# A change to a kernel

A Trainium2 kernel in raw Bass. Each change is traced through the code before it is run; then its result is given, and at the end why.

## The inputs

From the reference program:

~~~python
D_MODEL = 1024
BATCH = 1
SEQ = 1024
DEPTH = 1
EPS = 1e-6
RWKV_HEADS = 8
RWKV_HEAD_DIM = 64
D_RWKV = RWKV_HEADS * RWKV_HEAD_DIM
DECAY_LORA = 64
AAA_LORA = 64
GATE_LORA = 128
LN_X_EPS = 64e-5
MLA_HEADS = 8
QK_NOPE_DIM = 64
QK_ROPE_DIM = 32
QK_HEAD_DIM = QK_NOPE_DIM + QK_ROPE_DIM
V_HEAD_DIM = 64
D_MLA = MLA_HEADS * V_HEAD_DIM
Q_LORA = 256
KV_LORA = 128
ROPE_THETA = 10000.0
Q_BLOCK = 128
RWKV_COLS = 3 * D_RWKV + DECAY_LORA + AAA_LORA + GATE_LORA
MLA_COLS = Q_LORA + KV_LORA + QK_ROPE_DIM
N_BRANCHES = 2
D_IN = RWKV_COLS + MLA_COLS + N_BRANCHES * D_MODEL
D_BRANCH = 512
N_GROUPS = 4
EXPERTS_PER_GROUP = 8
N_EXPERTS = N_GROUPS * EXPERTS_PER_GROUP
TOP_K = 2
D_EXPERT = 256
kernel_name = "hybrid_rwkv7_mla_hmoe_adaln_block"
~~~

The reference program's inputs, by name, type and shape:

~~~text
x: float32 [1, 1024, 1024]
c: float32 [1, 1024]
positions: int32 [1, 1024]
w_ada: float32 [1, 1024, 6144]
b_ada: float32 [1, 6144]
g_norm_mix: float32 [1, 1024]
w_in: float32 [1, 1024, 4256]
mu_shift: float32 [1, 1792]
w0: float32 [1, 512]
w_decay_up: float32 [1, 64, 512]
a0: float32 [1, 512]
w_a_up: float32 [1, 64, 512]
w_g_up: float32 [1, 128, 512]
k_k: float32 [1, 512]
k_a: float32 [1, 512]
r_k: float32 [1, 8, 64]
ln_x_w: float32 [1, 512]
ln_x_b: float32 [1, 512]
g_q_a: float32 [1, 256]
w_uq: float32 [1, 256, 768]
g_kv_a: float32 [1, 128]
w_ukv: float32 [1, 128, 1024]
q_norm: float32 [1, 96]
k_norm: float32 [1, 96]
w_branch: float32 [1, 2, 512, 1024]
w_out: float32 [1, 1024, 1024]
g_norm_ffn: float32 [1, 1024]
w_router_group: float32 [1, 1024, 4]
b_router_group: float32 [1, 4]
w_router_expert: float32 [1, 1024, 32]
b_router_expert: float32 [1, 32]
w_e_gate: float32 [1, 32, 1024, 256]
w_e_up: float32 [1, 32, 1024, 256]
w_e_down: float32 [1, 32, 256, 1024]
~~~

## The kernel

This version passes the check below. Parts that the changes do not touch are left out, as marked.

~~~python
import math
from contextlib import ExitStack, contextmanager
import numpy as np
import concourse.bass as bass
from concourse import mybir
P = 128
D = 1024
SEQ = 1024
KD = D // P
NT = SEQ // P
EPS = 1e-6
HEADS = 8
N = 64
D_RWKV = HEADS * N
CT = D_RWKV // P
# ... lines 16 to 22 left out
NE, NG, EPG, FE = 32, 4, 8, 256
B = 3
NW = 3
NBLK = 48
SURE = 2 * SEQ // P
CHUNK = 64
LEVELS = [2, 4, 8, 16, 32]
DECAY = -math.exp(-0.5)
f32r = mybir.dt.float32r
f32 = mybir.dt.float32
i32 = mybir.dt.int32
u32 = mybir.dt.uint32
ALU = mybir.AluOpType
ACT = mybir.ActivationFunctionType
# ... lines 37 to 43 stand in the diff
    _at += _w
NCONST = _at
# ... lines 46 to 60 stand in the diff
    put("ones", 1.0)
    put("keep", np.broadcast_to(t % CHUNK != 0, (P, P)))
    put("freq", (10000.0 ** (-(np.arange(0, ROPE, 2) / ROPE)))[None, :])
    put("iota", np.arange(NBLK + 1)[None, :])
    put("id64", s % N == t[:, :N])
    put("thr", (np.arange(8) * P)[None, :])
    return c
PCOL = {}
_at = 0
for _name, _w in (("mu", RT), ("w0", CT), ("a0", CT), ("k_k", CT), ("k_a", CT), ("r_k", CT), ("ln_w", CT), ("ln_b", CT)):
    PCOL[_name] = (_at, _at + _w)
    _at += _w
NPCOL = _at
def lay_out(inputs):
    a = {n: np.asarray(v) for n, v in inputs.items()}
    o = dict(a)
    cols = [a[n].reshape(-1, P).T for n in
            ("mu_shift", "w0", "a0", "k_k", "k_a", "r_k", "ln_x_w", "ln_x_b")]
    o["pcol"] = np.concatenate(cols, 1)
# ... lines 80 to 86 left out
    o["w_router"] = np.concatenate([a["w_router_group"][0], a["w_router_expert"][0]], 1)\
        .reshape(KD, P, NG + NE).transpose(1, 0, 2)
    o["b_router"] = np.concatenate([a["b_router_group"], a["b_router_expert"]], 1)
    o["qk_gain"] = np.concatenate([a["q_norm"], a["k_norm"]], 1)
# ... lines 91 to 112 left out
def build(nc, x, c, w_ada, b_ada, g_norm_mix, g_norm_ffn, w_decay_up, w_a_up, w_g_up, g_q_a, w_uq, g_kv_a,
# ... lines 114 to 124 left out
    with ctx:
        def sb(st, name, shape, dt=f32):
            return st.enter_context(nc.sbuf_tensor(name, shape, dt))
# ... lines 128 to 152 left out
        ps = ctx.enter_context(nc.psum_tensor("ps", [P, 8, 512], f32))
        cst = sb(ctx, "cst", [P, NCONST])
# ... lines 155 to 159 left out
        YTM = sb(ctx, "YTM", [P, CT, SEQ])
# ... lines 161 to 170 left out
        def C(name):
            a, b = CONST[name]
            return cst[:, a:b]
# ... lines 174 to 179 left out
        class Rows:
# ... lines 181 to 195 left out
            def replicate(self, eng):
                eng.tensor_copy(self.crep[:], csig[:].unsqueeze(2).broadcast_to([P, KD, P])).then_inc(self.rep_s, 1)
# ... lines 198 to 217 left out
        with phase() as st:
# ... lines 219 to 226 left out
            with nc.Block() as block:
                @block.sync
                def _(sp):
# ... lines 230 to 232 left out
                    for dst, src in ((brow, b_ada[:, 0:2 * D]), (gmix, g_norm_mix)):
                        sp.dma_start(dst[:], src.broadcast_to(list(dst.shape))).then_inc(b_in, 16)
                    sp.dma_start(cst[:], consts).then_inc(const_in, 16)
# ... lines 236 to 271 left out
        with phase() as st:
            hh = sb(st, "hh", [P, KD, SEQ], f32r)
# ... lines 274 to 292 left out
            with nc.Block() as block:
# ... lines 294 to 321 left out
                def _(act):
# ... lines 323 to 337 left out
                    for t in range(NT):
# ... lines 339 to 341 left out
                        for g in range(2):
                            act.wait_ge(tr, 2 * t + g + 1)
                            ks = slice(4 * g, 4 * g + 4)
# ... lines 345 to 373 left out
                def _(dve):
# ... lines 375 to 382 left out
                    for half in range(2):
# ... lines 384 to 390 left out
                        for t in range(4 * half, 4 * half + 4):
                            if t >= 2:
                                dve.wait_ge(tr, 2 * t - 2)
# ... lines 394 to 423 left out
                def _(pe):
# ... lines 425 to 435 left out
                    for t in range(NT):
# ... lines 437 to 439 left out
                        for g in range(2):
# ... lines 441 to 444 left out
                            m.then_inc(tr, 1)
# ... lines 446 to 449 left out
                    def column_tile(b):
                        for n in range(2):
                            at = slice(n * 512, (n + 1) * 512)
# ... lines 453 to 473 left out
        with phase() as st:
# ... lines 475 to 482 left out
            with nc.Block() as block:
# ... lines 484 to 536 left out
                def _(pe):
                    pe.wait_ge(up_in, 32)
                    pe.wait_ge(low, 2)
                    for c_ in range(CT):
                        for j, (w, src, done) in enumerate(((wup[0:64], Z(WA)[0:64], dec),
# ... lines 542 to 544 left out
                            for n in range(2):
                                m = nc.tensor.matmul(ps[:, 2 * j + n], w[:, c_ * P:(c_ + 1) * P],
                                                     src[:, n * 512:(n + 1) * 512], start=True, stop=True)
                            m.then_inc(up_mm, 1)
                    for c_ in range(CT):
# ... lines 550 to 554 left out
                        for n in range(2):
                            m = nc.tensor.matmul(ps[:, 6 + n], C("heads"), sq[:, c_ % 2, n * 512:(n + 1) * 512],
                                                 start=True, stop=True)
                        m.then_inc(ss_mm, 1)
                    pe.wait_ge(dec, CT)
                    pe.wait_ge(a_done, CT)
                    rows2.products(pe, 0, CH * KD)
        yrow = YTM[:].rearrange("p c (t n) -> p (c t) n", n=D_RWKV)
        with phase() as st:
            cum = sb(st, "cum", [P, CT, P])
            ex = sb(st, "ex", [P, 4, CT, P])
            nr = sb(st, "nr", [P, CT, 2, P])
            bd = sb(st, "bd", [P, CT, P])
            kd = sb(st, "kd", [P, CT, P])
# ... lines 569 to 583 stand in the diff
            def tok_rows(i, h):
# ... lines 585 to 593 stand in the diff
            NL = len(LEVELS)
# ... lines 595 to 603 stand in the diff
                    def prepare(z, zseq):
                        nc.gpsimd.tensor_copy(vst[:], z(V0)[:, :, zseq]).then_inc(sm["vst"], 1)
                        nc.gpsimd.tensor_tensor(rk[:], z(R0)[:, :, zseq], z(K0)[:, :, zseq], ALU.mult)\
                          .then_inc(sm["pmul"], 1)
                    def ahead(i):
                        n = SEQ + 1
# ... lines 610 to 616 stand in the diff
                        zseq = bass.ds(j * P + 1, P)
                        pool.wait_ge(over, j + 1)
                        wait("ex", 1)
                        nc.gpsimd.tensor_tensor(ce[:, 0], aa[:, :, seq], ex[:, 3], ALU.mult).then_inc(sm["pmul"], 1)
                        nc.gpsimd.tensor_tensor(ce[:, 1], zT[:, K0:K0 + CT, zseq], ex[:, 3], ALU.mult)\
                          .then_inc(sm["pmul"], 1)
                        wait("ex", 2)
                        for ch in range(2):
                            end = ex[:, 0, :, (ch + 1) * CHUNK - 1:(ch + 1) * CHUNK]
                            nc.gpsimd.tensor_tensor(dg[:, ch], C("id64").unsqueeze(1).broadcast_to([P, CT, N]),
# ... lines 627 to 647 stand in the diff
                        prepare(ahead, zseq)
                @block.scalar
                def _(act):
                    def exponentials():
                        nc.scalar.activation(ex[:, 2:4], ex[:, 2:4], ACT.Exp).then_inc(sm["ex"], 1)
                        nc.scalar.activation(ex[:, 0], cum[:], ACT.Exp).then_inc(sm["ex"], 1)
# ... lines 654 to 660 stand in the diff
                        nc.scalar.activation(tok[:].rearrange("p a c n -> p (a c n)"),
                                             ps[:, 1:4].rearrange("p a n -> p (a n)"), ACT.Copy).then_inc(sm["tok"], 1)
                        nc.scalar.activation(nb[:, :, 0], ps[:, 0].rearrange("p (h n) -> p h n", n=N), ACT.Copy)\
                           .then_inc(sm["nb"], 1)
                        wait("bv", 1)
                        nc.scalar.activation(nb[:, :, 1], ps[:, 6].rearrange("p (h n) -> p h n", n=N), ACT.Copy)\
                           .then_inc(sm["bv_ev"], 1)
# ... lines 668 to 680 stand in the diff
                                exponentials()
                        for c_ in range(2):
# ... lines 683 to 693 stand in the diff
                    lw_next = lw_pad[:, P:].rearrange("p (c n) -> p c n", c=CT)
                    def scans(lw_, seq):
                        for c_ in range(CT):
                            nc.vector.tensor_tensor_scan(cum[:, c_], C("keep"),
                                                         lw_[:, c_, seq], 0.0, ALU.mult, ALU.add)\
                              .then_inc(sm["cum"], 1)
                    def exponents(before):
                        nc.vector.tensor_tensor(ex[:, 2], cum[:], before, ALU.subtract).then_inc(sm["pre"], 1)
                        end = chunks(cum[:])[:, :, CHUNK - 1:CHUNK]
                        nc.vector.tensor_tensor(chunks(ex[:, 3]), end.broadcast_to([P, 2 * CT, CHUNK]),
                                                chunks(cum[:]), ALU.subtract).then_inc(sm["pre"], 1)
# ... lines 705 to 711 stand in the diff
                        zseq = bass.ds(j * P + 1, P)
                        wait("ex", 1)
                        nc.vector.scalar_tensor_tensor(nr[:, :, 0], kk[:, :, seq], -1.0, ex[:, 2], ALU.mult, ALU.mult)\
                          .then_inc(sm["mul"], 1)
                        wait("ex", 2)
                        nc.vector.tensor_tensor(nr[:, :, 1], zT[:, R0:R0 + CT, zseq], ex[:, 0], ALU.mult)\
                          .then_inc(sm["mul"], 1)
                        wait("ex", 3)
# ... lines 720 to 734 stand in the diff
                        scans(lw_next, seq)
                        wait("cum", PER["cum"] + CT)
                        exponents(lw_next[:, :, seq])
# ... lines 738 to 773 stand in the diff
                            for c_ in range(CT):
                                m = nc.tensor.transpose(ps[:, bank, c_ * P:(c_ + 1) * P], src[:, c_], C("ident"))
                            m.then_inc(sm["tr"], 1)
                        wait("vst", 1)
                        four_transposes(3, vst)
                        wait("pmul", 1)
                        for c_ in range(CT):
                            m = nc.tensor.matmul(ps[:, 4, c_ * P:(c_ + 1) * P], headrk[:, c_], rk[:, c_],
                                                 start=True, stop=True)
                        m.then_inc(sm["bon"], 1)
                        wait("mul", 1)
                        four_transposes(0, nr[:, :, 0])
                        wait("pmul", 3)
# ... lines 787 to 815 stand in the diff
                                    wait("t0_ev", g + 1)
                                else:
# ... lines 818 to 881 stand in the diff
                        wait("st_ev", 2)
                        pe.sem_inc(over, 1)
        kst.close()
        with phase() as st:
            wg = sb(st, "wg", [P, D_RWKV])
            yc = sb(st, "yc", [P, NT, D_RWKV])
            sq = sb(st, "sq4", [P, 2, D_RWKV])
            mean = sb(st, "mean", [P, NT * HEADS])
            var = sb(st, "var", [P, NT * HEADS])
            part = sb(st, "part", [P, 2, CT, P])
            yT = sb(st, "yT", [P, CT, SEQ])
            gffn = sb(st, "gffn", [1, D])
            rows4 = Rows(st, 4 * D, 4)
            wg_in, cent, sq_s, var_s, root, yn, tr, gm, aff, fin, y_out, dch = sems(
                st, "wg_in", "cent", "sq_s", "var_s", "root4", "yn", "tr4", "gm4", "aff", "fin4", "y_out4", "dch4")
            def by_head(ap):
                return ap.rearrange("p (h n) -> p h n", n=N)
            with nc.Block() as block:
# ... lines 900 to 909 left out
                def _(dve):
                    link = Chain(dve, dch)
                    for t in range(NT):
                        hs = slice(t * HEADS, (t + 1) * HEADS)
                        link(nc.vector.tensor_reduce(mean[:, hs], by_head(yrow[:, t]), AX.X, ALU.add))
# ... lines 915 to 926 left out
                    nc.vector.tensor_scalar(var[:], var[:], 1.0 / N, LN_EPS, ALU.mult, ALU.add).then_inc(var_s, 1)
                    dve.wait_ge(root, 1)
                    link(nc.vector.reciprocal(var[:], var[:]))
                    for t in range(NT + 2):
                        if t < NT:
                            hs = slice(t * HEADS, (t + 1) * HEADS)
# ... lines 933 to 954 left out
                def _(act):
# ... lines 956 to 962 left out
                    for t in range(NT):
                        act.wait_ge(tr, t + 1)
# ... lines 965 to 970 left out
                def _(pe):
# ... lines 972 to 974 left out
                    for t in range(NT):
# ... lines 976 to 982 left out
                        m.then_inc(tr, 1)
# ... lines 984 to 990 left out
        with ExitStack() as st5:
            qkT = sb(st5, "qkT", [P, QK, SEQ])
            vv = sb(st5, "vv", [P, NT, HEADS, N])
            with phase() as st:
# ... lines 995 to 1019 left out
                with nc.Block() as block:
                    @block.sync
                    def _(sp):
                        sp.dma_start(zm[:].rearrange("p t n -> p (t n)"), zm_dram).then_inc(m_in, 16)
                        sp.dma_start(posi[:], pos).then_inc(m_in, 16)
                        sp.dma_start(g_row[:].rearrange("p a n -> p (a n)"),
                                     qk_gain.broadcast_to([P, 2 * QKD])).then_inc(m_in, 16)
                        sp.dma_start(g_lat[:, 0:Q_LORA], g_q_a.broadcast_to([P, Q_LORA])).then_inc(m_in, 16)
                        sp.dma_start(g_lat[:, Q_LORA:], g_kv_a.broadcast_to([P, KV_LORA])).then_inc(m_in, 16)
# ... lines 1029 to 1032 left out
                        for a_ in range(free.shape[0]):
                            sp.dma_start(free[a_], zrow[:].unsqueeze(1).broadcast_to([P, 8, D])).then_inc(z_out, 16)
                        sp.wait_ge(z_out, 16 * free.shape[0])
                    @block.gpsimd
                    def _(pool):
# ... lines 1038 to 1044 left out
                        def rope_keys(t):
                            if t >= QB:
                                pool.wait_ge(trq, 4 * (t - QB + 1))
                            nc.gpsimd.tensor_copy(
                                qk[:, t % QB, HEADS:, N:QKD],
                                zm[:, t, Q_LORA + KV_LORA:].unsqueeze(1).broadcast_to([P, HEADS, ROPE])).then_inc(pe_ev, 1)
# ... lines 1051 to 1113 left out
                    def _(dve):
# ... lines 1115 to 1122 left out
                        for i, shift in enumerate((0.0, 0.25)):
# ... lines 1124 to 1127 left out
                            src = ang[:]
                            for part_ in two_pi_parts():
                                link(nc.vector.scalar_tensor_tensor(trig[:, i], turns[:], -part_, src,
                                                                    ALU.mult, ALU.add))
                                src = trig[:, i]
# ... lines 1133 to 1241 left out
            with phase() as st:
# ... lines 1243 to 1254 left out
                with nc.Block() as block:
                    @block.tensor
                    def _(pe):
                        def scores(n):
# ... lines 1259 to 1261 left out
                            bank = 2 * (n % 2)
# ... lines 1263 to 1267 left out
                            at = (i % 4) * P
                            o = ps[:, bank + i // 4, at:at + P]
                            nc.tensor.matmul(o, q, kT_[:, i * P:(i + 1) * P], start=True, stop=False)
                            nc.tensor.matmul(o, C("ident"), C("causal"), start=False, stop=True).then_inc(s_mm, 1)
# ... lines 1272 to 1310 left out
                    def _(act):
                        for n, (h, i) in enumerate(items):
# ... lines 1313 to 1315 left out
                            bank = 2 * (n % 2)
# ... lines 1317 to 1326 left out
                    def _(dve):
                        def peak(n):
                            h, i = items[n]
                            dve.wait_ge(s_mm, n + 1)
                            bank = 2 * (n % 2)
# ... lines 1332 to 1364 left out
        with phase() as st:
            M = alias("M", [P, 2, KD, SEQ])
            G = sb(st, "G", [P, 2, KD, SEQ])
            hs = alias("hs", [P, 2, KD, SEQ])
# ... lines 1369 to 1373 left out
            hh, hl = hs[:, 0], hs[:, 1]
# ... lines 1375 to 1378 left out
            PIECE = 2
# ... lines 1380 to 1392 left out
            with nc.Block() as block:
                @block.sync
                def _(sp):
                    def gate_weights(i, br):
                        src = w_gates[bass.ds(i + br * KD, 1)].rearrange("a p k n -> (a p) (k n)")
                        sp.dma_start(wraw[:, br], src).then_inc(w_in[br], 16)
                    def branch_weights(i, b):
                        src = w_br[bass.ds(i, 1)].rearrange("a p b k n -> (a p) (b k n)")
                        sp.dma_start(wraw[:, b], src).then_inc(w_in[b], 16)
                    gate_weights(0, 0)
                    for j in range(KD // PIECE):
                        rows = slice(PIECE * j, PIECE * (j + 1))
# ... lines 1405 to 1424 left out
                def _(pe):
                    def gate_tile(i, br, first):
# ... lines 1427 to 1429 left out
                        for k in range(KD):
# ... lines 1431 to 1433 left out
                            for n in range(2):
                                at = slice(n * 512, (n + 1) * 512)
# ... lines 1436 to 1443 left out
                    def branch_tile(i, b, first):
                        pe.wait_ge(w_lo, 2 * i + (b + 1 + N_GATES))
                        for br, mov in enumerate(((yh, yl), (vh, v_lo7))):
# ... lines 1447 to 1452 left out
                            for n in range(2):
                                at = slice(n * 512, (n + 1) * 512)
# ... lines 1455 to 1465 left out
                    for t in range(NT):
                        if t >= 4:
                            pe.wait_ge(o_ev, t - 3)
                        rows = slice(t * P, (t + 1) * P)
                        for k in range(KD):
# ... lines 1471 to 1473 left out
                            for n in range(2):
                                at = slice(n * 512, (n + 1) * 512)
# ... lines 1476 to 1479 left out
                def _(act):
# ... lines 1481 to 1484 left out
                    for j in range(KD // PIECE):
                        rows = slice(PIECE * j, PIECE * (j + 1))
# ... lines 1487 to 1505 left out
                    def merged(i):
                        act.wait_ge(m_add, i + 1)
                        src, dst = (g[:, bass.ds(i, 1)].rearrange("p a n -> p (a n)") for g in (G[:, 0], mh))
# ... lines 1509 to 1524 left out
                def _(dve):
# ... lines 1526 to 1529 left out
                    for j in range(KD // PIECE):
                        rows = slice(PIECE * j, PIECE * (j + 1))
# ... lines 1532 to 1584 left out
        with phase() as st:
# ... lines 1586 to 1601 left out
            both = sb(st, "both", [P, NT, NE])
# ... lines 1603 to 1609 left out
            mods, ssq, msq, root, h2_s, h2_mid, tr, tr_ev, lmm, lg_s, dch, ge, gx, mm8, z_s, plc, tb_s, x1_out = sems(
# ... lines 1611 to 1614 left out
            with nc.Block() as block:
# ... lines 1616 to 1664 left out
                def _(dve):
# ... lines 1666 to 1688 left out
                    G, E = lg[:, :, 0:NG], lg[:, :, NG:]
# ... lines 1690 to 1774 left out
                    nc.tensor.matmul(ps[:, 6, 0:NT * NE], C("before"), sel, start=True, stop=True)
                    nc.tensor.matmul(ps[:, 7, 0:NT * NE], C("ones"), sel, start=True, stop=True).then_inc(mm8, 1)
        xst.close()
        with phase() as st:
# ... lines 1779 to 1788 left out
            gt_in, xt_s, xt_ev, gmm, sg_s, hid_mid, hid_s, ht, ht_ev, dmm, y_ev, stored, listed = sems(
# ... lines 1790 to 1842 left out
                                last = nc.tensor.transpose(ps[:, g, j * P:(j + 1) * P], rows[:, 4 * g + j], C("ident"))
# ... lines 1844 to 1850 left out
                            last = nc.tensor.transpose(ps[:, 4, k * P:(k + 1) * P], hrows[:, k], C("ident"))
# ... lines 1852 to 1963 left out
            rows = sb(st, "rows", [P, 2 * NT, D])
# ... lines 1965 to 2009 left out
~~~

## The check

Each version is built for the chip and then run in the instruction-level simulator with its race detector on. The run must end, and the outputs must be finite and agree with the reference within bounds. A version can fail by a data race, a semaphore race, a deadlock, NaN or inf, wrong values, a read of memory that it has not written, or a refusal by the build. The simulator fills memory that was never written with NaN and refuses most reads of bytes that still belong to an earlier tile.

## Change 1, to the kernel above

~~~diff
--- before.py
+++ after.py
@@ -37,7 +37,7 @@
 AX = mybir.AxisListType
 CONST = {}
 _at = 0
-for _name, _w in (("ident", P), ("mask4", 4 * P), ("up1", P), ("offt", len(LEVELS) * P), ("causal", P),
+for _name, _w in (("ident", P), ("mask4", 4 * CHUNK), ("up1", CHUNK), ("offt", len(LEVELS) * CHUNK), ("causal", P),
                   ("heads", P), ("before", P), ("ones", P), ("keep", P), ("freq", 16), ("iota", NBLK + 1),
                   ("thr", 8), ("id64", N)):
     CONST[_name] = (_at, _at + _w)
@@ -46,15 +46,14 @@
 def const_table():
     c = np.zeros((P, NCONST), np.float32)
     s, t = np.arange(P)[:, None], np.arange(P)[None, :]
-    same = s // CHUNK == t // CHUNK
     def put(name, v):
         a, b = CONST[name]
         c[:, a:b] = v
     put("ident", s == t)
-    before, upto = (s < t) & same, (s <= t) & same
-    put("mask4", np.concatenate([before, upto, before, upto], 1))
-    put("up1", (s // 2 == t // 2) & (s < t))
-    put("offt", np.concatenate([(s // (2 * b) == t // (2 * b)) & (s // b < t // b) for b in LEVELS], 1))
+    sc, tc = s % CHUNK, t[:, :CHUNK]
+    put("mask4", np.concatenate([sc < tc, sc <= tc, sc < tc, sc <= tc], 1))
+    put("up1", (sc // 2 == tc // 2) & (sc < tc))
+    put("offt", np.concatenate([(sc // (2 * b) == tc // (2 * b)) & (sc // b < tc // b) for b in LEVELS], 1))
     put("causal", np.where(t <= s, 0.0, -1e30))
     put("heads", s // N == t // N)
     put("before", s < t)
@@ -569,15 +568,15 @@
             ce = sb(st, "ce", [P, 2, CT, P])
             tok = sb(st, "tok", [P, 3, CT, P])
             nb = sb(st, "nb", [P, HEADS, 2, N])
-            mats = sb(st, "mats", [P, HEADS, 4, P])
-            off = sb(st, "off", [P, 2, 4, P])
-            xx = ce[:].rearrange("p a c n -> p (a c) n")
-            tt = sb(st, "tt", [P, HEADS, 2, P])
+            mats = sb(st, "mats", [P, HEADS, 4, CHUNK])
+            off = sb(st, "off", [P, 2, 4, CHUNK])
+            xx = ce[:, 0].rearrange("p c (h n) -> p (c h) n", n=CHUNK)
+            tt = sb(st, "tt", [P, HEADS, 2, CHUNK])
             wu = sb(st, "wu", [P, HEADS, 2, N])
             pt = sb(st, "pt", [P, CT, P])
-            mt = sb(st, "mt", [P, 2, CT, P])
+            mt = sb(st, "mt", [P, 2, CT, N])
             rk = sb(st, "rk", [P, CT, P])
-            S = sb(st, "S", [P, 2, CT, P])
+            S = sb(st, "S", [P, 2, CT, N])
             headrk = zT[:, WA, 0:CT * P].rearrange("p (c n) -> p c n", c=CT)
             dg = zT[:, WA, 512:1024].rearrange("p (h c n) -> p h c n", c=CT, h=2)
             vst = sb(st, "vst", [P, CT, P])
@@ -585,9 +584,9 @@
                 return tok[:, i, h // 2, 64 * (h % 2):64 * (h % 2) + 64]
             def v_rows(h):
                 return tok_rows(2, h)
-            PER = dict(cum=4, pre=2, ex=3, vst=1, mul=4, pmul=3, tr=4, tok=1, nb=1, pair=8, pair_ev=8, t0=4, t0_mm=2,
+            PER = dict(cum=4, pre=2, ex=3, vst=1, mul=4, pmul=3, tr=4, tok=1, nb=1, pair=4, pair_ev=4, t0=4, t0_mm=2,
                        t0_ev=2, off=10, x=10, x_ev=10, t=10, t_ev=10, bv=1, bv_ev=1, wu=2, wu_ev=2, pt=1, pt_ev=1,
-                       mr=1, mt_ev=2, dg=2, st=2, st_ev=2, y=1, y_ev=1, bon=1, bon_ev=1)
+                       mr=1, mt_ev=1, dg=2, st=2, st_ev=2, y=1, y_ev=1, bon=1, bon_ev=1)
             sm = {n: sem(st, "r_" + n) for n in PER}
             init = sem(st, "r_init")
             over = sem(st, "r_over")
@@ -595,9 +594,15 @@
             assert PER["off"] == 2 * NL
             def head(h):
                 return h // 2, slice(64 * (h % 2), 64 * (h % 2) + 64)
+            def chunks_first(ap):
+                return ap.rearrange("p c (h n) -> p h c n", n=CHUNK)
             def chunks(ap):
                 return ap.rearrange("p c (h n) -> p (c h) n", n=CHUNK)
             XB, DB = (0, 3), (1, 4)
+            PAIR = ((5, 6), (7, 4))
+            YB = (3, 6)
+            CHROWS = (slice(0, CHUNK), slice(CHUNK, P))
+            by_parity = mats[:].rearrange("p (c two) k n -> p two c (k n)", two=2)
             with nc.Block() as block:
                 @block.gpsimd
                 def _(pool):
@@ -610,7 +615,7 @@
                         return zT[:].rearrange("p a n -> p (a n)")[:, i * n + P:(i + CT) * n + P]\
                             .rearrange("p (a n) -> p a n", n=n)
                     prepare(lambda i: zT[:, i:i + CT], slice(1, P + 1))
-                    with pool.Fori(0, NT) as j:
+                    for j in range(NT):
                         def wait(name, n):
                             pool.wait_ge(sm[name], j * PER[name] + n)
                         seq = bass.ds(j * P, P)
@@ -627,21 +632,22 @@
                                                     end.broadcast_to([P, CT, N]), ALU.mult).then_inc(sm["dg"], 1)
                         for g in range(2):
                             hs = slice(4 * g, 4 * g + 4)
-                            wait("pair_ev", 4 * g + 4)
+                            wait("pair_ev", 2 * g + 2)
                             nc.gpsimd.tensor_tensor(tt[:, hs, 1], mats[:, hs, 0],
-                                                    C("up1").unsqueeze(1).broadcast_to([P, 4, P]), ALU.mult)\
+                                                    C("up1").unsqueeze(1).broadcast_to([P, 4, CHUNK]), ALU.mult)\
                               .then_inc(sm["t0"], 1)
                             wait("t0", 2 * g + 1)
                             nc.gpsimd.tensor_tensor(tt[:, hs, 1], tt[:, hs, 1],
-                                                    C("ident").unsqueeze(1).broadcast_to([P, 4, P]), ALU.add)\
+                                                    C("id64").unsqueeze(1).broadcast_to([P, 4, CHUNK]), ALU.add)\
                               .then_inc(sm["t0"], 1)
                         for l in range(NL):
-                            a = CONST["offt"][0] + l * P
+                            a = CONST["offt"][0] + l * CHUNK
                             for g in range(2):
                                 if l:
                                     wait("x", 2 * (l - 1) + g + 1)
                                 nc.gpsimd.tensor_tensor(off[:, g], mats[:, 4 * g:4 * g + 4, 0],
-                                                        cst[:, a:a + P].unsqueeze(1).broadcast_to([P, 4, P]), ALU.mult)\
+                                                        cst[:, a:a + CHUNK].unsqueeze(1)
+                                                        .broadcast_to([P, 4, CHUNK]), ALU.mult)\
                                   .then_inc(sm["off"], 1)
                         wait("tr", 1)
                         wait("bon_ev", 1)
@@ -654,7 +660,7 @@
                         nc.scalar.activation(ex[:, 1], cum[:], ACT.Exp, scale=-1.0).then_inc(sm["ex"], 1)
                     act.wait_ge(sm["pre"], 2)
                     exponentials()
-                    with act.Fori(0, NT) as j:
+                    for j in range(NT):
                         def wait(name, n):
                             act.wait_ge(sm[name], j * PER[name] + n)
                         wait("tr", 4)
@@ -668,13 +674,15 @@
                         for g in range(2):
                             wait("t0_mm", g + 1)
                             nc.scalar.activation(tt[:, 4 * g:4 * g + 4, 0],
-                                                 ps[:, XB[g]].rearrange("p (h n) -> p h n", n=P), ACT.Copy)\
+                                                 ps[:, XB[g], 0:4 * CHUNK].rearrange("p (h n) -> p h n", n=CHUNK),
+                                                 ACT.Copy)\
                                .then_inc(sm["t0_ev"], 1)
                         for l in range(NL):
                             for g in range(2):
                                 wait("x", 2 * l + g + 1)
                                 nc.scalar.activation(xx[:, 4 * g:4 * g + 4],
-                                                     ps[:, XB[g]].rearrange("p (h n) -> p h n", n=P), ACT.Copy)\
+                                                     ps[:, XB[g], 0:4 * CHUNK].rearrange("p (h n) -> p h n", n=CHUNK),
+                                                     ACT.Copy)\
                                    .then_inc(sm["x_ev"], 1)
                             if l == 0:
                                 wait("pre", PER["pre"] + 2)
@@ -683,11 +691,11 @@
                             wait("st", c_ + 1)
                             if c_ == 1:
                                 wait("y", 1)
-                            nc.scalar.activation(S[:, 1 - c_].rearrange("p c n -> p (c n)"), ps[:, 4 + c_], ACT.Copy).then_inc(sm["st_ev"], 1)
+                            nc.scalar.activation(S[:, 1 - c_].rearrange("p c n -> p (c n)"), ps[:, 4 + c_, 0:CT * N],
+                                                 ACT.Copy).then_inc(sm["st_ev"], 1)
                 @block.vector
                 def _(dve):
                     nc.vector.memset(S[:], 0.0).then_inc(init, 1)
-                    nc.vector.memset(mt[:], 0.0).then_inc(init, 1)
                     for c_ in range(CT):
                         nc.vector.tensor_scalar(headrk[:, c_], C("heads"), PC("r_k", c_), None, ALU.mult)\
                           .then_inc(init, 1)
@@ -705,7 +713,7 @@
                     scans(lw, slice(0, P))
                     dve.wait_ge(sm["cum"], CT)
                     exponents(lw[:, :, 0:P])
-                    with dve.Fori(0, NT) as j:
+                    for j in range(NT):
                         def wait(name, n):
                             dve.wait_ge(sm[name], j * PER[name] + n)
                         seq = bass.ds(j * P, P)
@@ -720,15 +728,18 @@
                         nc.vector.tensor_tensor(bd[:], aa[:, :, seq], ex[:, 1], ALU.mult).then_inc(sm["mul"], 1)
                         nc.vector.tensor_tensor(kd[:], zT[:, K0:K0 + CT, zseq], ex[:, 1], ALU.mult)\
                           .then_inc(sm["mul"], 1)
-                        for h in range(HEADS):
-                            wait("pair", h + 1)
-                            nc.vector.tensor_tensor(mats[:, h].rearrange("p a n -> p (a n)"), ps[:, 5 + h % 3],
-                                                    C("mask4"), ALU.mult).then_inc(sm["pair_ev"], 1)
                         wait("bon", 1)
                         wait("vst", 1)
                         nc.vector.tensor_tensor(zT[:, V0:V0 + CT, zseq], vst[:],
                                                 ps[:, 4].rearrange("p (c n) -> p c n", c=CT), ALU.mult)\
                           .then_inc(sm["bon_ev"], 1)
+                        for g in range(2):
+                            for hp in range(2):
+                                wait("pair", 2 * g + hp + 1)
+                                nc.vector.tensor_tensor(by_parity[:, hp, 2 * g:2 * g + 2],
+                                                        ps[:, PAIR[g][hp]].rearrange("p (c m) -> p c m", c=2),
+                                                        C("mask4").unsqueeze(1).broadcast_to([P, 2, 4 * CHUNK]),
+                                                        ALU.mult).then_inc(sm["pair_ev"], 1)
                         wait("mul", 4)
                         wait("pmul", 3)
                         wait("dg", 2)
@@ -738,36 +749,31 @@
                         for l in range(NL):
                             for g in range(2):
                                 wait("t", 2 * l + g + 1)
-                                hs = slice(4 * g, 4 * g + 4)
-                                nc.vector.tensor_tensor(tt[:, hs].rearrange("p h a n -> p (h a n)"),
-                                                        tt[:, hs].rearrange("p h a n -> p (h a n)"),
-                                                        ps[:, DB[g]:DB[g] + 2].rearrange("p a n -> p (a n)"), ALU.add)\
-                                  .then_inc(sm["t_ev"], 1)
+                                ks = slice(0, 2) if l < NL - 1 else slice(1, 2)
+                                now = tt[:, 4 * g:4 * g + 4, ks]
+                                add = ps[:, DB[g]].rearrange("p (h a n) -> p h a n", h=4, a=2)[:, :, ks]
+                                nc.vector.tensor_tensor(now, now, add, ALU.add).then_inc(sm["t_ev"], 1)
                         for g in range(2):
                             wait("wu", g + 1)
                             nc.vector.tensor_copy(wu[:, 4 * g:4 * g + 4].rearrange("p h a n -> p (h a n)"),
                                                   ps[:, XB[g]]).then_inc(sm["wu_ev"], 1)
                         wait("dg", 2)
                         wait("mr", 1)
-                        for i in range(2):
-                            half = slice(64 * i, 64 * i + 64)
-                            for ch in range(2):
-                                m = nc.vector.tensor_tensor(
-                                    mt[half, ch, :, half],
-                                    ps[half, 1 + ch].rearrange("p (c n) -> p c n", c=CT)[:, :, half],
-                                    dg[half, ch], ALU.add)
-                            m.then_inc(sm["mt_ev"], 1)
+                        nc.vector.tensor_tensor(mt[:].rearrange("p a c n -> p a (c n)"), ps[:, 1:3, 0:CT * N],
+                                                dg.rearrange("p a c n -> p a (c n)"), ALU.add).then_inc(sm["mt_ev"], 1)
                         wait("pt", 1)
-                        nc.vector.tensor_tensor(pt[:], ps[:, 7].rearrange("p (c n) -> p c n", c=CT), nr[:, :, 1],
-                                                ALU.add).then_inc(sm["pt_ev"], 1)
+                        nc.vector.tensor_tensor(chunks_first(pt[:]),
+                                                ps[:, 0:8:7, 0:CT * CHUNK].rearrange("p a (c n) -> p a c n", c=CT),
+                                                chunks_first(nr[:, :, 1]), ALU.add).then_inc(sm["pt_ev"], 1)
                         wait("y", 1)
-                        nc.vector.tensor_copy(yrow[:, bass.ds(j, 1)].rearrange("p a n -> p (a n)"), ps[:, 6])\
+                        nc.vector.tensor_copy(yrow[:, bass.ds(j, 1)].rearrange("p a (c h n) -> p (a h) c n", c=CT, n=N),
+                                              ps[:, 3:7:3, 0:CT * N].rearrange("p h (c n) -> p h c n", c=CT))\
                           .then_inc(sm["y_ev"], 1)
                 @block.tensor
                 def _(pe):
-                    pe.wait_ge(init, 2 + CT)
+                    pe.wait_ge(init, 1 + CT)
                     pe.sem_inc(over, 1)
-                    with pe.Fori(0, NT) as j:
+                    for j in range(NT):
                         def wait(name, n):
                             pe.wait_ge(sm[name], j * PER[name] + n)
                         def four_transposes(bank, src):
@@ -787,29 +793,36 @@
                         four_transposes(1, ce[:, 0])
                         four_transposes(2, ce[:, 1])
                         wait("mul", 4)
+                        for c_ in range(CT):
+                            g = c_ // 2
+                            if c_ == 2:
+                                wait("bon_ev", 1)
+                            for i, src in enumerate((bd, kd)):
+                                for hp in range(2):
+                                    half = slice(64 * hp, 64 * hp + 64)
+                                    for rows in CHROWS:
+                                        at = (c_ % 2) * 4 * CHUNK + i * 2 * CHUNK
+                                        m = nc.tensor.matmul(
+                                            ps[rows, PAIR[g][hp], at:at + 2 * CHUNK]
+                                            .rearrange("p (a n) -> p a n", a=2),
+                                            src[half, c_, rows], nr[half, c_, :, rows], start=True, stop=True)
+                                    if c_ % 2 and i:
+                                        m.then_inc(sm["pair"], 1)
+                        wait("tok", 1)
+                        wait("pair_ev", 4)
                         for h in range(HEADS):
-                            c_, half = head(h)
-                            if h >= 3:
-                                wait("pair_ev", h - 2)
-                            bank = ps[:, 5 + h % 3]
-                            both = nr[half, c_].rearrange("p a n -> p (a n)")
-                            nc.tensor.matmul(bank[:, 0:2 * P], bd[half, c_], both, start=True, stop=True)
-                            nc.tensor.matmul(bank[:, 2 * P:4 * P], kd[half, c_], both, start=True, stop=True)\
-                              .then_inc(sm["pair"], 1)
-                        wait("tok", 1)
-                        wait("pair_ev", HEADS)
-                        for h in range(HEADS):
-                            m = nc.tensor.matmul(ps[:, 6, h * N:(h + 1) * N], mats[:, h, 2], v_rows(h),
-                                                 start=True, stop=True)
+                            for rows in CHROWS:
+                                m = nc.tensor.matmul(ps[rows, 6, h * N:(h + 1) * N], mats[rows, h, 2], v_rows(h)[rows],
+                                                     start=True, stop=True)
                         m.then_inc(sm["bv"], 1)
                         wait("nb", 1)
                         for g in range(2):
                             wait("t0", 2 * g + 2)
                             for h in range(4):
-                                m = nc.tensor.transpose(ps[:, XB[g], h * P:(h + 1) * P], tt[:, 4 * g + h, 1],
-                                                        C("ident"))
+                                for rows in CHROWS:
+                                    m = nc.tensor.matmul(ps[rows, XB[g], h * CHUNK:(h + 1) * CHUNK],
+                                                         tt[rows, 4 * g + h, 1], C("id64")[rows], start=True, stop=True)
                             m.then_inc(sm["t0_mm"], 1)
-                        wait("bon_ev", 1)
                         for l in range(NL):
                             for g in range(2):
                                 if l == 0:
@@ -818,64 +831,87 @@
                                     wait("t_ev", 2 * (l - 1) + g + 1)
                                 wait("off", 2 * l + g + 1)
                                 for h in range(4):
-                                    m = nc.tensor.matmul(ps[:, XB[g], h * P:(h + 1) * P], off[:, g, h],
-                                                         tt[:, 4 * g + h, 0], start=True, stop=True)
+                                    for rows in CHROWS:
+                                        m = nc.tensor.matmul(ps[rows, XB[g], h * CHUNK:(h + 1) * CHUNK],
+                                                             off[rows, g, h], tt[rows, 4 * g + h, 0],
+                                                             start=True, stop=True)
                                 m.then_inc(sm["x"], 1)
                             for g in range(2):
                                 wait("x_ev", 2 * l + g + 1)
                                 for h in range(4):
-                                    o = ps[:, DB[g] + h // 2, (h % 2) * 2 * P:(h % 2) * 2 * P + 2 * P]
+                                    o = ps[:, DB[g], h * 2 * CHUNK:(h + 1) * 2 * CHUNK]
                                     hh = 4 * g + h
-                                    nc.tensor.matmul(o[:, 0:P], tt[:, hh, 1], xx[:, hh], start=True, stop=True)
-                                    m = nc.tensor.matmul(o[:, P:2 * P], xx[:, hh], tt[:, hh, 1], start=True, stop=True)
+                                    if l < NL - 1:
+                                        for rows in CHROWS:
+                                            nc.tensor.matmul(o[rows, 0:CHUNK], tt[rows, hh, 1], xx[rows, hh],
+                                                             start=True, stop=True)
+                                    for rows in CHROWS:
+                                        m = nc.tensor.matmul(o[rows, CHUNK:], xx[rows, hh], tt[rows, hh, 1],
+                                                             start=True, stop=True)
                                 m.then_inc(sm["t"], 1)
                         wait("bv_ev", 1)
                         for g in range(2):
                             wait("t_ev", 2 * (NL - 1) + g + 1)
                             for h in range(4):
-                                m = nc.tensor.matmul(ps[:, XB[g], h * P:(h + 1) * P], tt[:, 4 * g + h, 1],
-                                                     nb[:, 4 * g + h].rearrange("p a n -> p (a n)"),
-                                                     start=True, stop=True)
+                                for rows in CHROWS:
+                                    m = nc.tensor.matmul(ps[rows, XB[g], h * P:(h + 1) * P], tt[rows, 4 * g + h, 1],
+                                                         nb[rows, 4 * g + h].rearrange("p a n -> p (a n)"),
+                                                         start=True, stop=True)
                             m.then_inc(sm["wu"], 1)
                         wait("wu_ev", 2)
                         for h in range(HEADS):
-                            o = ps[:, 6, h * N:(h + 1) * N]
-                            nc.tensor.matmul(o, mats[:, h, 1], wu[:, h, 1], start=(h == 0), stop=False,
-                                             skip_group_check=True)
-                            nc.tensor.matmul(o, mats[:, h, 3], v_rows(h), start=False, stop=False,
-                                             skip_group_check=True)
-                        for ch in range(2):
-                            rows = slice(64 * ch, 64 * ch + 64)
-                            for h in range(HEADS):
-                                c_, half = head(h)
-                                at = slice(c_ * P + 64 * (h % 2), c_ * P + 64 * (h % 2) + 64)
-                                nc.tensor.matmul(ps[half, 1 + ch, at], wu[rows, h, 0], tok_rows(0, h)[rows],
-                                                 start=True, stop=True)
-                                nc.tensor.matmul(ps[half, 4 + ch, at], tok_rows(0, h)[rows], wu[rows, h, 1],
-                                                 start=(h < 2), stop=False, skip_group_check=True)
-                                m = nc.tensor.matmul(ps[half, 4 + ch, at], tok_rows(1, h)[rows], v_rows(h)[rows],
-                                                     start=False, stop=False, skip_group_check=True)
+                            c_, half = head(h)
+                            at = slice(c_ * N, (c_ + 1) * N)
+                            for rows in CHROWS:
+                                nc.tensor.matmul(ps[rows, YB[h % 2], at], mats[rows, h, 1], wu[rows, h, 1],
+                                                 start=(c_ == 0), stop=False, skip_group_check=True)
+                            for rows in CHROWS:
+                                nc.tensor.matmul(ps[rows, YB[h % 2], at], mats[rows, h, 3], v_rows(h)[rows],
+                                                 start=False, stop=False, skip_group_check=True)
+                        for c_ in range(CT):
+                            at = slice(c_ * N, (c_ + 1) * N)
+                            for ch, rows in enumerate(CHROWS):
+                                for h in (2 * c_, 2 * c_ + 1):
+                                    half = head(h)[1]
+                                    nc.tensor.matmul(ps[half, 1 + ch, at], wu[rows, h, 0], tok_rows(0, h)[rows],
+                                                     start=True, stop=True)
+                            for ch, rows in enumerate(CHROWS):
+                                for h in (2 * c_, 2 * c_ + 1):
+                                    half = head(h)[1]
+                                    nc.tensor.matmul(ps[half, 4 + ch, at], tok_rows(0, h)[rows], wu[rows, h, 1],
+                                                     start=(c_ == 0), stop=False, skip_group_check=True)
+                            for ch, rows in enumerate(CHROWS):
+                                for h in (2 * c_, 2 * c_ + 1):
+                                    half = head(h)[1]
+                                    m = nc.tensor.matmul(ps[half, 4 + ch, at], tok_rows(1, h)[rows], v_rows(h)[rows],
+                                                         start=False, stop=False, skip_group_check=True)
                         m.then_inc(sm["mr"], 1)
-                        for h in range(HEADS):
-                            c_, half = head(h)
-                            m = nc.tensor.matmul(ps[half, 7, c_ * P:(c_ + 1) * P], wu[:, h, 0], mats[:, h, 1],
-                                                 start=True, stop=True)
+                        for c_ in range(CT):
+                            for ch, rows in enumerate(CHROWS):
+                                for h in (2 * c_, 2 * c_ + 1):
+                                    half = head(h)[1]
+                                    m = nc.tensor.matmul(ps[half, 7 * ch, c_ * CHUNK:(c_ + 1) * CHUNK], wu[rows, h, 0],
+                                                         mats[rows, h, 1], start=True, stop=True)
                         m.then_inc(sm["pt"], 1)
                         wait("mt_ev", 2)
                         pe.wait_ge(over, j + 1)
                         for ch in range(2):
                             if ch == 1:
                                 wait("st_ev", 1)
-                            for c_ in range(CT):
-                                m = nc.tensor.matmul(ps[:, 4 + ch, c_ * P:(c_ + 1) * P], mt[:, ch, c_], S[:, ch, c_],
-                                                     start=False, stop=(c_ == CT - 1), skip_group_check=True)
+                            for h in range(HEADS):
+                                c_, half = head(h)
+                                m = nc.tensor.matmul(ps[half, 4 + ch, c_ * N:(c_ + 1) * N], mt[half, ch, c_],
+                                                     S[half, ch, c_], start=False, stop=(c_ == CT - 1),
+                                                     skip_group_check=True)
                             m.then_inc(sm["st"], 1)
                             if ch == 0:
                                 wait("pt_ev", 1)
-                            rows = slice(64 * ch, 64 * ch + 64)
-                            for c_ in range(CT):
-                                m = nc.tensor.matmul(ps[rows, 6, c_ * P:(c_ + 1) * P], pt[:, c_, rows], S[:, ch, c_],
-                                                     start=False, stop=(c_ == CT - 1), skip_group_check=True)
+                            rows = CHROWS[ch]
+                            for h in range(HEADS):
+                                c_, half = head(h)
+                                m = nc.tensor.matmul(ps[rows, YB[h % 2], c_ * N:(c_ + 1) * N], pt[half, c_, rows],
+                                                     S[half, ch, c_], start=False, stop=(c_ == CT - 1),
+                                                     skip_group_check=True)
                             if ch == 1:
                                 m.then_inc(sm["y"], 1)
                         wait("y_ev", 1)
~~~

### Trace

**Step 1. The hunks in order.**
- Constants: `mask4`, `up1`, `offt` shrink from P-wide to CHUNK-wide blocks, and `const_table` fills them from `s % CHUNK`.
- Buffers: `mats`, `off`, `tt`, `mt`, `S` shrink; `xx` now lies over `ce[:, 0]` only.
- `PER`: `pair` and `pair_ev` go 8 to 4, and `mt_ev` goes 2 to 1.
- Helpers: `chunks_first`, `PAIR`, `YB`, `CHROWS`, `by_parity` are new.
- Pool, Activation, Vector and PE loops: `Fori` becomes `for j in range(NT)`.
- Pool: the `pair_ev` wait and mask shapes change; `id64` replaces `ident`.
- Activation: evacuates only the first 256 columns of XB banks 0 and 3, and of banks 4 and 5.
- Vector: drops the `mt` memset; `bon_ev` moves ahead of the pairs; four pair evacuations; partial `tt` add; one `mt` add; `pt` from banks 0 and 7; `y` from banks 3 and 6.
- PE: `init` wait falls by one; every matmul of the chunk is split by row halves; banks for pairs, y and pt move. The line `wait("mt_ev", 2)` stays as context.

**Step 2. Constants and shapes.** CHUNK is 64. `mask4` is 256 wide, and four [P,64] blocks fill it. `up1` is 64 wide; `offt` is 5*64 = 320, from five blocks of 64. The pool slice `cst[:, a:a + CHUNK]` with `a = offt + l*64` ends at 320 for l=4. All widths agree.

**Step 3. `init`.** Does the lower wait still count? The old count was two memsets plus CT = 6; one memset plus four `headrk` writes gives 5, matching `pe.wait_ge(init, 1 + CT)`. Is `mt` then read unwritten? The Vector add writes `mt` whole: [P, 2, 256] from `ps[:, 1:3, 0:256]`, so no byte needs the memset.

**Step 4. Pairs.** On PE, `if c_ % 2 and i` fires for c_=1 and c_=3 with i=1, once per hp: four increments, as `PER["pair"]=4`. Vector waits `2*g + hp + 1` = 1, 2, 3, 4. Each increment rides the last matmul into its bank: 5, 6, then 7, 4. Columns are `at` = 0, 128, 256, 384, each 128 wide, which fill 512. Two row tiles never share a bank and quadrant here, because hp picks the bank and `rows` picks the output quadrants.

Bank 4 still holds the bonus product. PE waits `bon_ev` 1 at c_=2 before writing bank 4, and Vector issues `bon_ev` before it waits for any pair, so there is neither a conflict nor a cycle. The pool waits `pair_ev` 2 and 4, and heads 4g..4g+3 are covered by both parities of c = 2g, 2g+1.

**Step 5. Triangular inverse.** The `t0` matmuls write 4*64 columns of banks 0 and 3 after `nb`, which follows `tok` on the same Activation queue; transposed rows in banks 0..3 are gone by then. `o` in DB banks 1 and 4 takes h*128, four heads, 512 columns. For l=4 only the second half is written, and Vector then picks `ks = slice(1, 2)`, so no stale half is read. Is `xx` overwriting `ce` too early? Activation writes it after `wait("tr", 4)`, after the transposes of `ce`. That closes.

**Step 6. State and y banks.** `YB` is (3, 6): bank 3 was the XB bank, drained at `wu_ev` 2; bank 6 held `bv`, drained before `bv_ev` 1. `start=(c_ == 0)` occurs once per bank and row half. The Trainium skill's PSUM page says such a first matmul clears bits over the bank and only the quadrants written, so the other row half keeps its sums. In banks 4 and 5, `start=(c_ == 0)` occurs once per half. The `mr` increment rides the last matmul of c_=3: one per trip. `pt` goes to banks 0 and 7, drained at `wu_ev` 2 and `pair_ev` 4.

**Step 7. `mt_ev`.** Does the count still meet its wait? Writer, Vector: `nc.vector.tensor_tensor(mt[:]..., ALU.add).then_inc(sm["mt_ev"], 1)`, once per trip; the old loop over i gave two. Reader, PE: `wait("mt_ev", 2)`, where `wait` expands to `pe.wait_ge(sm[name], j * PER[name] + n)`.

With `PER["mt_ev"]=1`, trip j=0 asks for 0*1 + 2 = 2. After trip 0 of Vector the semaphore stands at 1. Trip j=3 would ask for 5 with 4 given by trips 0..3; j=7 would ask for 9 while eight trips give 8 in all. The last wait can never be met even without a cycle.

**Step 8. Can Vector run ahead and supply the second increment?** After its `mt_ev` increment in trip 0, Vector runs `wait("pt", 1)`. PE has issued `pt` before its `mt_ev` wait, so Vector passes, adds into `pt` and increments `pt_ev`. It then runs `wait("y", 1)`. The `y` increment is on the ch=1 matmul of PE, which stands after `wait("mt_ev", 2)` in the PE stream.

So PE waits for `mt_ev` 2, which needs Vector in trip 1; Vector in trip 0 waits for `y` 1, which needs PE past that wait. Activation sits at `wait("st", 1)`, also an increment after PE's wait, and the pool stops at its trip 1 `over` wait, `pool.wait_ge(over, 2)`, since PE raises `over` to 2 only at its trip end. No other printed line increments `mt_ev`; the recurrence hunks that touch it are printed whole. The cycle is closed in trip 0.

**Step 9. Remaining places, legality.** `ps[:, 0:8:7]` takes banks 0 and 7, and `ps[:, 3:7:3]` banks 3 and 6; both step along the free dimension, so partitions stay in dim 0. Vector instructions with PSUM have one PSUM input each. Matmul operands start at partitions 0 or 64, both sides alike, outputs at 0 or 64: legal tile positions. In `yrow[...]` the grouping `(a h)` joins a dimension of size 1 with h; a strict merge could refuse it, but no printed line says so.

**Step 10. Weighing.** The pair, inverse and bank changes hold together by count and by bank. The stuck wait comes in trip 0 on every schedule. A build refusal over an access pattern is only possible, and nothing printed supports it. The forecast is that the simulator stops with PE waiting on `mt_ev` and Vector on `y`: a deadlock.

Verdict before the run: it deadlocks (chance of passing: 2 in 100).

### Result

The version deadlocked.

~~~text
DeadlockException: Deadlock detected!
simulate(): machine quiescent with 11 timeline(s) still parked — deadlock:
  Core 0: DVE waits for PE, PE waits for DVE.
  The program has branches, so an instruction said to be still to come may never run.
  Core 0: DVE is stuck at I-2020 (TensorCopy, kernel.py:769): r_y (Sem214) is 0 and must be >= 1. PE I-2938 (Matmult, kernel.py:912) would add 1, but comes 32 instructions after I-2904, where PE is stuck; 7 more instructions would add to it.
  Core 0: PE is stuck at I-2904 (EventSemaphore, just before kernel.py:903): r_mt_ev (Sem210) is 1 and must be >= 2. DVE I-2075 (TensorTensor, kernel.py:762) would add 1, but comes 31 instructions after I-2020, where DVE is stuck; 6 more instructions would add to it.
  Core 0: ACT is stuck at I-1678 (Activation, kernel.py:694): r_st (Sem212) is 0 and must be >= 1. PE I-2912 (Matmult, kernel.py:903) would add 1, but comes 8 instructions after I-2904, where PE is stuck; 15 more instructions would add to it.
  Core 0: SP is stuck at I-6481 
~~~

## Trying a fix

Steps 7 and 8 of the trace already found this fault. PE is stuck at I-2904, where `r_mt_ev` (Sem210) is 1 and must be 2; DVE I-2075 follows I-2020, where DVE waits for `r_y`. One whole-tile add leaves one increment per trip, so the wait must ask for 1.

~~~diff
--- before.py
+++ after.py
@@ -894,5 +894,5 @@
                                                          mats[rows, h, 1], start=True, stop=True)
                         m.then_inc(sm["pt"], 1)
-                        wait("mt_ev", 2)
+                        wait("mt_ev", 1)
                         pe.wait_ge(over, j + 1)
                         for ch in range(2):
~~~

Trip j now waits for j + 1, exactly what the one Vector add per trip supplies, and that add writes all of `mt`. The next increment needs the next trip's `mr`, so it follows this wait. Other printed counts agree with `PER`, and the banks are drained before reuse. The remaining risk is a race or wrong value in the second half of a trip, where the deadlock stopped the run; the printed rows, banks and start flags make that unlikely. Chance of passing: 90 in 100.

The patched version passed the check.

The run confirms the cure: the one Vector add per trip now meets PE's wait, and all eight trips end with outputs inside the bounds; the patched version was not run on a chip. The patch adds no order beyond the one that PE needs before it reads `mt`, and it gives up no part of the change. The new banks and row halves passed together, so no single hunk of them is proven alone.

## Why change 1 failed

A wait written as `j * PER[name] + n` can be met only if the increments that do not themselves lie behind that wait reach this count. They may come from code before the loop, as for `cum` and `pre`, or from the trips. For `mt_ev` nothing comes before the loop, one trip gives 1 and the first wait asks for 2; Vector's next trip lies behind PE's own wait. The rule comes from the code's arithmetic, and the run confirms it.

In the kernel before the change the same line was right, because `PER` held 2 and the loop over `i` incremented twice. The semaphore and the in-order streams are the program's, so a chip would hang too (not run).

The trace in hindsight. Steps 7 and 8 decided the case, and both hold. Step 1 says too much in "every matmul of the chunk is split by row halves": the bonus matmul of `headrk` and `rk` into bank 4 is an unchanged line and stays whole.

Step 9 left open whether the grouping `(a h)` might be refused. The result settles that: the program was built, and the copy that waits on `y` is in it. The pool's place in step 8 is read from the code; the printed part of the message does not show it.

The deadlock stopped the first run in trip 0, after the pair, inverse, `mr` and `pt` matmuls and before the matmuls that read `mt` and `pt` and all later trips. The patched version ran all eight trips and passed, which bears out the bank and count reasoning of those steps as a whole.

To carry over. When several increments are merged into one and a per-trip constant is lowered, recompute every wait on that semaphore, also the unchanged context lines, as trip times constant plus offset against the increments given by then.
